# A change to a kernel

A Trainium2 kernel in raw Bass. Each change is traced through the code before it is run; then its result is given, and at the end why.

## The inputs

From the reference program:

~~~python
D_MODEL = 1024
BATCH = 1
SEQ = 1024
DEPTH = 1
CHUNK = 64
D_MIX = D_MODEL
D_A = D_MIX // 2
H_A = 4
C_A = D_A // H_A
MIX_BLOCK = 128
D_B = D_MIX - D_A
HEAD_DIM = 64
H_B = D_B // HEAD_DIM
KV_B = 2
GQA = H_B // KV_B
WINDOW = 128
WIN_CHUNKS = WINDOW // CHUNK
N_BUCKETS = 32
MAX_DISTANCE = 128
IN_WIDTH = 2 * D_A + D_B + 2 * KV_B * HEAD_DIM
D_FF = -(-8 * D_MODEL // (3 * 256)) * 256
EPS = 1e-6
NEG = -1e30
kernel_name = "hybrid_sgu_swa_sink_t5_trunk"
_drawn_inputs = setup_inputs
def setup_inputs(seed: int = 0) -> dict:
    key = jax.random.key(seed)
    ks = jax.random.split(key, 18)
    f32 = jnp.float32
    nrm = lambda k, shape, s: jax.random.normal(k, shape, f32) * s
    return {
        "x": nrm(ks[0], (BATCH, SEQ, D_MODEL), 1.0),
        "mix_norm_g": 1.0 + nrm(ks[1], (DEPTH, D_MODEL), 0.05),
        "w_in": nrm(ks[2], (DEPTH, D_MODEL, IN_WIDTH), D_MODEL ** -0.5),
        "sgu_ln_g": 1.0 + nrm(ks[3], (DEPTH, D_A), 0.05),
        "sgu_ln_b": nrm(ks[4], (DEPTH, D_A), 0.02),
        "sgu_w": nrm(ks[5], (DEPTH, H_A, MIX_BLOCK, MIX_BLOCK), MIX_BLOCK ** -0.5),
        "sgu_b": 1.0 + nrm(ks[6], (DEPTH, H_A, MIX_BLOCK), 0.1),
        "sinks": nrm(ks[7], (DEPTH, H_B), 0.5),
        "rel_bias": nrm(ks[8], (N_BUCKETS, H_B), 0.5),
        "group_norm_g": 1.0 + nrm(ks[9], (DEPTH, D_MIX), 0.05),
        "w_out": nrm(ks[10], (DEPTH, D_MIX, D_MODEL), D_MIX ** -0.5),
        "ffn_norm_g": 1.0 + nrm(ks[11], (DEPTH, D_MODEL), 0.05),
        "w_gate": nrm(ks[12], (DEPTH, D_MODEL, D_FF), D_MODEL ** -0.5),
        "w_up": nrm(ks[13], (DEPTH, D_MODEL, D_FF), D_MODEL ** -0.5),
        "w_down": nrm(ks[14], (DEPTH, D_FF, D_MODEL), D_FF ** -0.5),
        "final_norm_g": 1.0 + nrm(ks[15], (D_MODEL,), 0.05),
    }
def setup_inputs(seed=0):
    import zlib
    import numpy as np
    out = dict(_drawn_inputs(seed))
    spreads = {}
    factors = {'sgu_ln_g': 11.454, 'sgu_ln_b': 27.865, 'sinks': 46.696, 'sgu_b': 3.105}
    for name, (base, spread) in spreads.items():
        noise = np.random.default_rng([zlib.crc32(name.encode()), seed]).standard_normal(out[name].shape)
        drawn = base * np.exp(spread * noise) if base else spread * noise
        out[name] = __import__('jax').numpy.asarray(drawn.astype(out[name].dtype))
    for name, factor in factors.items():
        out[name] = (out[name] * factor).astype(out[name].dtype)
    return out
~~~

## The kernel

This version passes the check below. Parts that the changes do not touch are left out, as marked.

~~~python
import concourse.bass as bass
from concourse import mybir
from contextlib import ExitStack
def bucket_runs(chunk, window, n_buckets, max_distance):
    nb = n_buckets // 2
    exact = nb // 2
    assert max_distance == exact * 2 ** ((nb - exact) // 2)
    def bucket(rel):
        n = abs(rel)
        far = n if n < exact else min(exact + (n * n // (exact * exact)).bit_length() - 1, nb - 1)
        return (nb if rel > 0 else 0) + far
    runs = []
# ... lines 13 to 18 left out
def hybrid_trunk_layer(nc, x, xT, mix_gT, w_in, sgu_wT_in, gainsT, sgu_b, sinks, rel_bias,
# ... lines 20 to 23 left out
    ROWS, D = x.shape
    T = ROWS // P
    K = D // P
# ... lines 27 to 29 left out
    DH = (D - DA) // HB
    KV = 2
    G = HB // KV
    CH = 64
# ... lines 34 to 36 left out
    FT = w_gate.shape[1] // P
    IT = FT // 2
# ... lines 39 to 41 left out
    C = 512
    HT = T // 2
    assert T == 8 and K == 8 and HA == 4 and G == 4 and D == 2 * C and DA == C
# ... lines 45 to 56 left out
    xs = [at(f"xs{s}", 96 + 4 * s, [P, D]) for s in range(4)]
# ... lines 58 to 63 left out
    raw = [at(f"raw{s}", 160 + 4 * s, [P, D]) for s in range(2)]
# ... lines 65 to 75 left out
    PR = ("P1", "P2", "P6", "P5", "P7", "P3", "P4")
# ... lines 77 to 98 left out
    S = at("S", 16, [P, KV, 2, 2, WIN])
# ... lines 100 to 104 left out
    woA_hi, woA_lo = at("woA_hi", 64, [P, HA, D], F32R), at("woA_lo", 80, [P, HA, D], F32R)
    woB_hi, woB_lo = at("woB_hi", 32, [P, G, D], F32R), at("woB_lo", 48, [P, G, D], F32R)
    woB_raw = [at(f"woB_raw{j}", 128 + 4 * j, [P, D]) for j in range(4)]
    xr = [at(f"xr{s}", a, [P, D]) for s, a in enumerate((160, 164, 26))]
    x2n = at("x2n", 196.25, [P, D])
    ffn_gB = at("ffn_gB", 202, [P, D])
    x2_sq_last = at("x2_sq_last", 16, [P, D])
# ... lines 112 to 120 left out
    COMBO_HI.update(B11=B11[:, :, 0], B21=B21[:, :, 0])
    COMBO_LO.update(B11=B11[:, :, 1], B21=B21[:, :, 1])
# ... lines 123 to 125 left out
    w_l = {(p, m): at(f"{p}_lo{m}", LO_AT[p][m], [P, 4, P], F32R) for p in LO_AT for m in range(2)}
    w_h = {(p, m): at(f"{p}_hi{m}", HI_AT[p][m], [P, 4, P], F32R) for p in LO_AT for m in range(2)}
    A21s = [at(f"A21s{m}", 188 + 2 * m, [P, 4, P]) for m in range(2)]
    A22s = [at(f"A22s{m}", 192 + 2 * m, [P, 4, P]) for m in range(2)]
    A11x = [at(f"A11x{m}", 26 + 2 * m, [P, 4, P]) for m in range(2)]
    G1, G2, G5 = at("G1", 56, [P, C]), at("G2", 58, [P, C]), at("G5", 60, [P, C])
    U1 = [at("U1a", 62, [P, C]), at("U1b", 24, [P, C])]
    U2, U5, U4 = at("U2", 30, [P, C]), at("U5", 26, [P, C]), at("U4", 28, [P, C])
    Q1, Q2, Q4 = at("Q1", 196.25, [P, C]), at("Q2", 198.25, [P, C]), at("Q4", 160, [P, C])
    WQ = C // 2
    wd = at("wd", 162, [P, 4, WQ])
    SLOTS_AT = (128, 136, 144, 152, 64, 72, 80, 112, 120, 88, 96, 104)
    NSLOT = len(SLOTS_AT)
    ra = [at(f"ra{n}", a, [P, C]) for n, a in enumerate(SLOTS_AT)]
    ra_lo = [at(f"ra_lo{n}", a, [P, C], F32R) for n, a in enumerate(SLOTS_AT)]
    ra_hi = [at(f"ra_hi{n}", a + 2, [P, C], F32R) for n, a in enumerate(SLOTS_AT)]
    rb = [at(f"rb{n}", a + 4, [P, C]) for n, a in enumerate(SLOTS_AT)]
    rb_lo = [at(f"rb_lo{n}", a + 4, [P, C], F32R) for n, a in enumerate(SLOTS_AT)]
    rb_hi = [at(f"rb_hi{n}", a + 6, [P, C], F32R) for n, a in enumerate(SLOTS_AT)]
    Y = at("Y", 32, [P, T, D])
    fin_g = at("fin_g", 168, [P, D])
    junk = at("junk", 172, [P, D])
    c0 = [0]
    def cols(n):
        c0[0] += n
        assert c0[0] <= 256
        return small[:, c0[0] - n:c0[0]]
    gains = cols(NV)
    grp_g, ln_g, ln_b = gains[:, 0:K], gains[:, K:K + HA], gains[:, K + HA:NV]
    ssq_x, ms_x, rstd_x = cols(T), cols(T), cols(T)
    st_v, mv_v, ms_v, rstd_v = cols(6), cols(2 * T), cols(T), cols(T)
    ssqA, msA, rA = cols(T), cols(T), cols(T)
    ssqB, msB, rB = cols(T), cols(T), cols(T)
    sinks_rep, neg_sink = cols(HB), cols(HB)
    smax, neg_m, sink_d, den, sink_e, den_all, rden = (cols(HB) for _ in range(7))
    minus_half, mix_g = cols(T), cols(K)
    late = at("late", 207, [P, 64])
# ... lines 163 to 168 stand in the diff
    a_dram = {n: nc.dram_tensor(f"act_{n}", [IT, P, C], F32, kind="Internal") for n in ("A11", "A12", "A22", "S1", "S2", "S3", "S4")}
    wT_dram = nc.dram_tensor("w_down_T", [IT, 4, P, C], F32, kind="Internal")
    xt = x.rearrange("(t p) d -> t p d", p=P)
    assert tuple(xT.shape) == (2, K, P, C) and tuple(mix_gT.shape) == (P, K)
    ot = out.rearrange("(t p) d -> t p d", p=P)
    w_in_k = w_in.rearrange("(k p) n -> p k n", p=P)
    w_gate_k = w_gate.rearrange("(k p) n -> p k n", p=P)
    w_up_k = w_up.rearrange("(k p) n -> p k n", p=P)
    w_gu = (w_gate_k, w_up_k)
    w_down_f = w_down.rearrange("(f p) n -> f p n", p=P)
    COL = {"k": 2 * DA + HB * DH, "v": 2 * DA + HB * DH + KV * DH}
    ITEMS = ["k", "v"]
    UNITS = [(c, h) for c in ITEMS for h in range(2)]
    IN_A = {"P1": (0, 0), "P2": (0, 1), "P7": (1, 0), "P3": (0, 1), "P4": (1, 1)}
    IN_BANK_A, IN_BANK_B = (0, 1, 2, 7), (5, 6)
    IN_ORDER = {p: (2, 3, 0, 1) if p == "P4" else (0, 1, 2, 3) for p in PR}
    CORNER_ORDER = {p: (2, 3, 0, 1) if p in ("P2", "P4") else (0, 1, 2, 3) for p in PR}
    BLOCK = (32, 32, 16, 16)
    IN_SLOT = tuple(n * b for n in (4, 2, 3) for b in BLOCK)
    D_SCALED, D_SPLITS = {"D2": 0, "D1": 4, "D3": 8, "D4": 16}, ("D2", "D1", "D3", "D4")
    COPIED, ADDED, CORNERS = ("P1", "P6", "P5"), ("P2", "P5", "P7", "P3"), ("P2", "P7", "P3", "P4")
    CORNER = {"P2": (0, 1), "P7": (1, 0), "P3": (0, 0), "P4": (1, 1)}
    GATES = ((0, 1), (2, 1), (1, 0), (3, 0), (0, 0), (2, 0), (1, 1), (3, 1))
    GATE_U = (GP[:, 2], GP[:, 3], V[:, 2], V[:, 3], U[:, 2], U[:, 3], W[0][:], W[1][:])
    SQUARE_TO = (1, 0, 2, 3, 0, 3, 0, 3)
    YA_SUMS = ((1, 0, 2), (2, 3, 4), (2, 0, 5), (2, 3, 6), (1, 0, 7), (1, 3, 8))
    YA_ROWS = (2, 3, 4, 5, 0, 1, 6, 7)
    YA_TOTALS = ((V[:, 2], 4), (roots[1], 6))
    IN_PRODUCTS, W_SPLITS, W_SUMS, D_SPLIT, IN_COPIES, IN_ADDS = 32, 30, 16, 16, 12, 16
    def in_at(p, i):
        return 4 + 4 * PR.index(p) + IN_ORDER[p].index(i) + 1
    def in_split_at(p, i):
        return 2 + 4 * PR.index(p) + i + 1
    def copied_at(p, i):
        return 4 * COPIED.index(p) + i + 1
    def added_at(p, i):
        return 4 * ADDED.index(p) + i + 1
    def corner_at(p, i):
        return 4 + 4 * CORNERS.index(p) + CORNER_ORDER[p].index(i) + 1
    def in_bank(p, i):
        return IN_BANK_A[i] if p in ("P1", "P6", "P7", "P4") else IN_BANK_B[i % 2]
    OPENS = ("P1", "P2", "P5")
    ROWS_OF = {"P1": "B11", "P2": "B21", "P3": "B22", "P4": "T4", "P5": "T1", "P6": "T2", "P7": "T3"}
    IDX = {(p, m): 2 * n + m for n, p in enumerate(PR) for m in range(2)}
    NP = 2 * len(PR)
    PREP = [[("P1", 0), ("P1", 1), ("P2", 0), ("P6", 0), ("P2", 1), ("P6", 1)] + [(p, m) for p in ("P5", "P4", "P7", "P3") for m in range(2)]]
    PREP += [[(p, m) for p in ("P1", "P2", "P6", "P4", "P5", "P7", "P3") for m in range(2)]] * (IT - 1)
    SUMS = [[(n, m) for n in order for m in range(2)] for order in [("S1", "S2", "S4", "S3")] + [("S1", "S2", "S3", "S4")] * (IT - 1)]
    SUMS[1] = [(n, m) for m in range(2) for n in ("S1", "S2", "S3")] + [("S4", m) for m in range(2)]
    WD_AT = [[0]] + [[2 * i - 1, 2 * i] for i in range(1, IT - 1)] + [[2 * IT - 3, 2 * IT - 2, 2 * IT - 1]]
    OUT = [(0, 0), (0, 1)] + [u for r in range(T - 1) for u in ((r + 1, 0), (r + 1, 1), (r, 2), (r, 3))] + [(T - 1, 2), (T - 1, 3)]
    def out_at(r, n):
        return OUT.index((r, n)) + 1
    H2_BANK = {(r, kh): 7 for r in range(T) for kh in range(2)}
    H2_BANK.update({(T - 2, 1): 2, (T - 1, 0): 0, (T - 1, 1): 1})
    COMBOS = ("T1", "T3", "B22", "T4")
    BANK_A = ((3, 4), (2, 7))
    BANK_B, BANK_C = (5, 6), (0, 1)
    DOWN_BANK = {"P1": (2, 7, 5, 6), "P2": (3, 4, 0, 1)}
    DOWN_BANK.update(P6=DOWN_BANK["P1"], P7=DOWN_BANK["P1"], P4=DOWN_BANK["P1"], P5=DOWN_BANK["P2"], P3=DOWN_BANK["P2"])
    DOWN_A = {"P1": "A11", "P2": "A12", "P3": "S4", "P4": "A22", "P5": "S1", "P6": "S2", "P7": "S3"}
    DOWN_T = {"P5": 1, "P6": 3, "P7": 0, "P4": 2}
    DOWN_W = {"P1": (0, 0), "P2": (1, 0), "P3": (1, 1)}
    DOWN_Y = {"P1": (0, 0), "P2": (0, 0), "P6": (0, 1), "P5": (HT, 1), "P7": (HT, 1), "P3": (0, 1), "P4": (HT, 0)}
    STEPS = [(p, j) for p in PR for j in range(IT)]
    NSTEP = len(STEPS)
    AHEAD = 5
    def bank(i, p, m):
        return BANK_A[i % 2][m] if p in ("P1", "P6", "P7", "P4") else BANK_B[m] if p == "P2" else BANK_C[m]
    def summed_at(i, n, m):
        return W_SUMS + 8 * i + SUMS[i].index((n, m)) + 1
    def split_at(i, p, m):
        return W_SPLITS + NP * i + PREP[i].index((p, m)) + 1
    def done_at(i, p, m):
# ... lines 243 to 248 stand in the diff
        def sem(name):
            return ctx.enter_context(nc.semaphore(name))
        ident_set, ident_ready, consts_ready, zero_ready = (sem(n) for n in ("ident_set", "ident_ready", "consts_ready", "zero_ready"))
        wv0_in, rel_in, setup_in, ffng_in, fin_in = (
            sem(n) for n in ("wv0_in", "rel_in", "setup_in", "ffng_in", "fin_in"))
        bias_out, bias_in, rel_built = sem("bias_out"), sem("bias_in"), sem("rel_built")
        wT_ready, rowsum_done, Bc_ready, sinks_ready = (sem(n) for n in ("wT_ready", "rowsum_done", "Bc_ready", "sinks_ready"))
        x_in = [sem(f"x_in{s}") for s in range(4)]
        x_sq, x_mse, x_rstd, rstd_T, root_rows_ready, roots_out, roots_in, hT0_hi_ready, hT_hi_ready, hT_ready = (
            sem(n) for n in ("x_sq", "x_mse", "x_rstd", "rstd_T", "root_rows_ready", "roots_out", "roots_in", "hT0_hi_ready", "hT_hi_ready", "hT_ready"))
        block_in = [sem(f"block_in{k}") for k in range(K)]
        LOADED = [16 if k == 0 else 32 for k in range(K)]
        wv_hi_ready, wv_split = sem("wv_hi_ready"), sem("wv_split")
        va_done, v_ready, v_bn, v_stats, v_mse, v_rstd, vn_ready = (
            sem(n) for n in ("va_done", "v_ready", "v_bn", "v_stats", "v_mse", "v_rstd", "vn_ready"))
        raw_in = [sem(f"raw_in{s}") for s in range(2)]
        slot_in = [sem(f"slot_in{n}") for n in range(NSLOT)]
        d_scaled, d_summed = sem("d_scaled"), sem("d_summed")
        c_out = sem("c_out")
        mix_done, ya_mixed, u_ready, ya_gated, ya_hi_ready, ya_ready, ya_total, ya_squared, ya_summed, ssqA_ready, msA_ready, rA_ready = (
            sem(n) for n in ("mix_done", "ya_mixed", "u_ready", "ya_gated", "ya_hi_ready", "ya_ready", "ya_total", "ya_squared", "ya_summed",
                             "ssqA_ready", "msA_ready", "rA_ready"))
        vwin_T, vwin_ready, vshift_in = sem("vwin_T"), sem("vwin_ready"), sem("vshift_in")
        logits_done, s_added, s_max, negm_ready, sinkd_ready, p_ready, sinke_ready, den_ready, rden_ready, pn_ready = (
            sem(n) for n in ("logits_done", "s_added", "s_max", "negm_ready", "sinkd_ready", "p_ready", "sinke_ready",
                             "den_ready", "rden_ready", "pn_ready"))
        p_T, pT_ready, pv_done, ybraw_ready, yb_hi_ready, yb_ready, yb_squared, yb_summed, yb_halved, yb_T, yb_totalled, msB_ready, rB_ready = (
            sem(n) for n in ("p_T", "pT_ready", "pv_done", "ybraw_ready", "yb_hi_ready", "yb_ready", "yb_squared", "yb_summed", "yb_halved", "yb_T", "yb_totalled",
                             "msB_ready", "rB_ready"))
        wo_hi_ready, wo_split = sem("wo_hi_ready"), sem("wo_split")
        x2_stored = [sem(f"x2_stored{s}") for s in range(3)]
        out_done, out_added, x2_sq, ms2_ready, rstd2_ready, x2n_ready, h2_T, h2_ready = (
            sem(n) for n in ("out_done", "out_added", "x2_sq", "ms2_ready", "rstd2_ready", "x2n_ready", "h2_T",
                             "h2_ready"))
        A11_in, A12_in, A2_in = ([sem(f"{n}_in{m}") for m in range(2)] for n in ("A11", "A12", "A2"))
        w_hi_ready, w_split, w_summed = sem("w_hi_ready"), sem("w_split"), sem("w_summed")
# ... lines 285 to 290 left out
        y_in, step_hi, step_split, step_done, prod_out, y_added = (
            sem(n) for n in ("y_in", "step_hi", "step_split", "step_done", "prod_out", "y_added"))
        half_sq, half_mse = sem("half_sq"), sem("half_mse")
        x2n_half = sem("x2n_half")
        ssq_ready, fin_mse, fin_rstd, fin_ready, stored = (sem(n) for n in ("ssq_ready", "fin_mse", "fin_rstd", "fin_ready", "stored"))
        block = ctx.enter_context(nc.Block())
        @block.sync
        def _(sp):
# ... lines 299 to 308 left out
            def in_block(dst, i, f, kh, done):
                c, ks = 2 * (i % 2) + f, slice(4 * kh, 4 * kh + 4)
# ... lines 311 to 478 left out
            def step_load(s):
                p, j = STEPS[s]
                n = s % NSLOT
                if s >= NSLOT:
                    sp.wait_ge(step_done, s - NSLOT + 1)
# ... lines 484 to 493 left out
            for i in range(IT):
                last = i == IT - 1
# ... lines 496 to 516 left out
                if last:
                    sp.wait_ge(A11_out[0], 16 * (IT // 2 + 1))
                    sp.wait_ge(A11_out[1], 16 * (IT // 2))
# ... lines 520 to 529 left out
            sp.wait_ge(prod_done, done_at(IT - 1, "P7", 1))
            for n in (6, 7, 8):
                step_load(n)
            sp.wait_ge(prod_done, done_at(IT - 1, "P4", 1))
            for n in ("A12", "S1", "S2", "S3", "S4"):
                a_store(IT - 1, n)
# ... lines 536 to 538 left out
            sp.wait_ge(A12_S_out, 80 * IT)
            step_load(11)
            sp.wait_ge(x2_stored[2], 32)
            sp.wait_ge(A22_out, 16 * IT)
            for s in range(NSLOT, NSTEP):
                if s == 2 * IT:
                    sp.wait_ge(wd_out, 16 * 2 * IT)
                step_load(s)
                if s % 2 == 0 and s < NSLOT + 2 * T:
                    r = (s - NSLOT) // 2
                    sp.dma_start(Y[:, r, :], x2_dram.ap()[r]).then_inc(y_in if r < HT else fin_in, 16)
                if s == NSLOT + 2 * T:
                    sp.dma_start(fin_g[:], final_norm_g.partition_broadcast(P)).then_inc(fin_in, 16)
            n = 0
            for r in range(T):
                for cs in STORES[r]:
                    n += 1
                    sp.wait_ge(fin_ready, n if r < T - 1 else T + 1)
                    sp.dma_start(ot[r][:, cs], Y[:, r, cs]).then_inc(stored, 16)
            sp.wait_ge(stored, 16 * n)
        @block.gpsimd
        def _(pool):
# ... lines 561 to 565 left out
            def root(src, ms, dst, n, mse, done, value):
                nc.gpsimd.tensor_scalar(ms, src, 1.0 / n, EPS, ALU.mult, ALU.add).then_inc(mse, 1)
                pool.wait_ge(mse, value)
                nc.gpsimd.tensor_tensor(dst, ms, minus_half[:, 0:dst.shape[1]], ALU.pow).then_inc(done, 1)
            def x_roots(h):
                cs = slice(HT * h, HT * h + HT)
                pool.wait_ge(x_sq, HT * h + HT)
                root(ssq_x[:, cs], ms_x[:, cs], rstd_x[:, cs], D, x_mse, x_rstd, h + 1)
            def v_root(r):
                pool.wait_ge(v_stats, r + 1)
                nc.gpsimd.tensor_scalar(ms_v[:, r:r + 1], mv_v[:, 2 * r + 1:2 * r + 2], EPS, None, ALU.add).then_inc(v_mse, 1)
# ... lines 577 to 603 left out
            for i in range(4):
                pool.wait_ge(slot_in[8 + i], 2 * BLOCK[i])
                combine(s1[i][:], s1[i][:], stg[i][:], ALU.add).then_inc(w_summed, 1)
# ... lines 607 to 616 left out
            def gate(g):
# ... lines 618 to 621 left out
                slot = vn[:, h, HT * half:HT * half + HT].rearrange("p t n -> p (t n)")
                combine(slot, slot, GATE_U[g], ALU.mult).then_inc(ya_gated, 1)
            def ya_sum(n):
# ... lines 625 to 628 left out
                combine(V[:, dst], V[:, dst], V[:, src], ALU.add).then_inc(ya_summed, 1)
            def rootA(half):
                cs = slice(HT * half, HT * half + HT)
# ... lines 632 to 652 left out
            def w_sum(i, n, m):
                sub = nc.gpsimd.tensor_tensor
                if n == "S1":
# ... lines 656 to 658 left out
                    sub(w_r["P5", m][:], A21s[m][:], A22s[m][:], ALU.add).then_inc(w_summed, 1)
# ... lines 660 to 677 left out
            def yb_sums(r):
                pool.wait_ge(yb_squared, r + 1)
                nc.gpsimd.tensor_tensor(yb_sq[:, 0:2], yb_sq[:, 0:2], yb_sq[:, 2:4], ALU.add).then_inc(yb_halved, 1)
# ... lines 681 to 683 left out
                nc.gpsimd.tensor_tensor(yb_sum4[:], yb_sq[:, 0], yb_sq[:, 1], ALU.add).then_inc(yb_summed, 1)
            yb_sums(0)
            for r in range(T):
# ... lines 687 to 694 left out
                if r >= 1:
                    pool.wait_ge(x2_sq, r)
                    root(ssq2[:, r - 1:r], ms2[:, r - 1:r], rstd2[:, r - 1:r], D, ms2_ready, rstd2_ready, r)
# ... lines 698 to 712 left out
            def a_sums(i):
# ... lines 714 to 716 left out
                nc.gpsimd.tensor_tensor(Q1[:], U2[:], U5[:], ALU.add).then_inc(a_summed, 1)
# ... lines 718 to 728 left out
            root(ssq2[:, T - 1:T], ms2[:, T - 1:T], rstd2[:, T - 1:T], D, ms2_ready, rstd2_ready, T)
# ... lines 730 to 734 left out
            for i in range(IT):
# ... lines 736 to 739 left out
                if i + 1 < IT:
# ... lines 741 to 745 left out
            for r in range(HT):
                pool.wait_ge(ssq_ready, r + 1)
                root(ssq_f[:, r:r + 1], ms_f[:, r:r + 1], rstd_f[:, r:r + 1], D, fin_mse, fin_rstd, r + 1)
            pool.wait_ge(half_sq, HT)
            nc.gpsimd.tensor_scalar(ms_h, ssq_h, 1.0 / D, EPS, ALU.mult, ALU.add).then_inc(half_mse, 1)
            pool.wait_ge(half_mse, 1)
            for r in range(HT, T - 1):
                pool.wait_ge(ssq_ready, r + 1)
                nc.gpsimd.tensor_scalar(ms_f[:, r:r + 1], ssq_f[:, r:r + 1], 1.0 / D, ms_h[:, r - HT:r - HT + 1], ALU.mult, ALU.add).then_inc(fin_mse, 1)
                pool.wait_ge(fin_mse, r + 1)
                nc.gpsimd.tensor_tensor(rstd_f[:, r:r + 1], ms_f[:, r:r + 1], minus_half[:, 0:1], ALU.pow).then_inc(fin_rstd, 1)
            pool.wait_ge(fin_mse, T)
            nc.gpsimd.tensor_tensor(rstd_f[:, T - 1:T], ms_f[:, T - 1:T], minus_half[:, 0:1], ALU.pow).then_inc(fin_rstd, 1)
        @block.tensor
        def _(pe):
            mm = nc.tensor.matmul
            def split_mm(dst, lhs, rhs, start, stop, onto=False):
                mm(dst, lhs[0], rhs[0], start=start, stop=False, skip_group_check=onto)
                mm(dst, lhs[0], rhs[1], start=False, stop=False, skip_group_check=onto)
                return mm(dst, lhs[1], rhs[0], start=False, stop=stop, skip_group_check=onto)
            def gate_block(h, k):
# ... lines 767 to 769 left out
                for t in range(HT):
                    rows = slice(t * P, (t + 1) * P)
                    last = split_mm(ps[:, HT * h + t, :], (hT_hi[h][:, k, rows], hT_lo[h][:, k, rows]), (wv_hi[:, k], wv_lo[:, k]), k == 0, k == K - 1)
# ... lines 773 to 804 left out
            def unit(j):
# ... lines 806 to 810 left out
                for k in range(K):
                    last = split_mm(ps[:, j % 2, :], (w_hi[s][:, k], w_lo[s][:, k]), (hT_hi[half][:, k], hT_lo[half][:, k]), k == 0, k == K - 1)
                last.then_inc(prod_done, 1)
            IN_ROWS = {"P1": (hT_hi[1][:, 0:4], hT_lo[1][:, 0:4]), "P2": (hT_hi[1][:, 4:8], hT_lo[1][:, 4:8]), "P3": (hT_hi[0][:, 4:8], hT_lo[0][:, 4:8])}
            IN_ROWS.update({p: (D_hi[n][:], D_lo[n][:]) for p, n in (("P6", "D2"), ("P5", "D1"), ("P7", "D3"), ("P4", "D4"))})
            def in_product(p, i):
# ... lines 817 to 851 left out
                rows = IN_ROWS[p]
                for k in range(4):
                    last = split_mm(ps[:, in_bank(p, i), :], (hi[:, k], lo[:, k]), (rows[0][:, k], rows[1][:, k]), k == 0 and not onto, k == 3, onto)
# ... lines 855 to 892 left out
            def logits(r):
# ... lines 894 to 900 left out
                for ci in range(2):
                    c = 2 * r + ci
                    for tp in range(2):
                        for g in range(KV):
                            rows = slice(g * DH, (g + 1) * DH)
                            q = qT[r // HT][rows, c % (NCH // 2), 2 * tp:2 * tp + 2, :].rearrange("p t q -> p (t q)")
                            last = mm(ps[:, 3 + g, (2 * ci + tp) * P:(2 * ci + tp + 1) * P], q, kT[rows, c * CH:c * CH + WIN],
# ... lines 908 to 955 left out
            def out_unit(r, n):
# ... lines 957 to 973 left out
                cs = slice(h * C, (h + 1) * C)
                for k in range(4):
                    if n == 2 and r == 0:
                        pe.wait_ge(wo_split, HA + k + 1)
                    last = split_mm(ps[:, u % 3, :], (lhs[0][:, k, :], lhs[1][:, k, :]), (rhs[0][:, k, cs], rhs[1][:, k, cs]), k == 0, k == 3)
# ... lines 979 to 1025 left out
            def product(i, p, m):
# ... lines 1027 to 1034 left out
                        pe.wait_ge(silu_done, 4 * (i - 2) + 4)
                    if i >= 2 and m == 1:
                        pe.wait_ge(a_ready, 4 * (i - 2) + 4)
                    if i == 0 and m == 0:
                        pe.wait_ge(s_added, 2 * T + 1)
                    if i == 1:
                        pe.wait_ge(h2_ready, 2 * T)
                elif p == "P2":
                    if i:
                        pe.wait_ge(c_summed, IN_ADDS + 6 * (i - 1) + 1 + m)
                    elif m == 0:
                        pe.wait_ge(pT_ready, 2 * T)
                    else:
                        pe.wait_ge(yb_totalled, T)
                elif p == "P6":
                    pe.wait_ge(copied, IN_COPIES + 6 * i + 1 + m)
                elif p == "P5":
                    if i:
                        pe.wait_ge(c_summed, IN_ADDS + 6 * (i - 1) + 5 + m)
                    else:
                        pe.wait_ge(h2_ready, 2 * T)
                elif p == "P7":
                    pe.wait_ge(copied, IN_COPIES + 6 * i + 3 + m)
                elif p == "P3":
                    pe.wait_ge(copied, IN_COPIES + 6 * i + 5 + m)
                else:
                    pe.wait_ge(c_summed, IN_ADDS + 6 * i + 3 + m)
                dst = ps[:, bank(i, p, m), :].rearrange("p (t n) -> p t n", n=P)
                rows = ROWS_OF[p]
                for k in range(4):
                    last = split_mm(dst, (w_h[p, m][:, k], w_l[p, m][:, k]), (COMBO_HI[rows][:, :, k, :], COMBO_LO[rows][:, :, k, :]),
                                    k == 0 and p in OPENS, k == 3, p not in OPENS)
                last.then_inc(prod_done, 1)
            for i in range(IT):
                for p in PR:
                    for m in range(2):
                        product(i, p, m)
# ... lines 1072 to 1082 stand in the diff
                if j == 0:
                    if p == "P2":
                        pe.wait_ge(a_ready, 4 * IT)
                        pe.wait_ge(c_summed, IN_ADDS + 6 * IT)
                    if p not in ("P1", "P2"):
                        pe.wait_ge(y_added, HT * (PR.index(p) - 1))
                for n in range(HT):
                    last = down_tile(s, n, j == 0 and p in OPENS, j == IT - 1)
                    if n == HT - 1:
                        last.then_inc(step_done, 1)
# ... lines 1093 to 1105 stand in the diff
            def square(r):
                act_e.wait_ge(x_in[r % 4], 16 * (r // 4 + 1))
                actv(xs[r % 4][:], xs[r % 4][:], ACT.Square, accum_out=ssq_x[:, r:r + 1]).then_inc(x_sq, 1)
            def xT_block(h, k):
                act_e.wait_ge(block_in[k], LOADED[k] + 16 * h)
                actv(hT_hi[h][:, k, :], hT_raw[h][:, k, :], ACT.Copy, scale=mix_g[:, k:k + 1]).then_inc(hT_hi_ready, 1)
            def wv_block(k):
                if k == 0:
                    act_e.wait_ge(wv0_in, 32)
                else:
                    act_e.wait_ge(block_in[k], LOADED[k])
                actv(wv_hi[:, k, :], wv_raw[k // 2][:, k % 2, :], ACT.Copy).then_inc(wv_hi_ready, 1)
            def gated_rows(r):
                act_e.wait_ge(va_done, r + 1)
                act_e.wait_ge(x_rstd, r // HT + 1)
                if r >= 4:
                    act_e.wait_ge(vn_ready, r - 3)
                actv(v_sb[r % 4][:], ps[:, r, :], ACT.Gelu_apprx_tanh, scale=rstd_x[:, r:r + 1]).then_inc(v_ready, 1)
            def item(c):
                n = ITEMS.index(c)
                act_e.wait_ge(raw_in[n], 16)
                actv(w_hi[n][:].rearrange("p k n -> p (k n)"), raw[n][:], ACT.Copy).then_inc(w_hi_ready, 1)
            act_e.dma_start(mix_g, mix_gT).then_inc(wv0_in, 16)
            for k in range(K):
                wv_block(k)
                if k:
                    xT_block(0, k)
            for r in range(HT):
                xT_block(1, 2 * r)
                square(r)
                xT_block(1, 2 * r + 1)
            for r in range(HT):
                gated_rows(r)
            item("k")
            square(4)
            square(5)
            item("v")
# ... lines 1143 to 1444 left out
            def copy_product(i, n):
# ... lines 1446 to 1480 left out
                actv(dst[:], ps[:, bank(i, p, m), :], ACT.Copy).then_inc(copied, 1)
            def gate_silu(i, n):
# ... lines 1483 to 1486 left out
                else:
                    act_e.wait_ge(prod_done, done_at(i, "P4", 0))
                    act_e.wait_ge(a_ready, 4 * i + 2)
                    actv(G5[:], ps[:, bank(i, "P4", 0), :], ACT.Silu).then_inc(silu_done, 1)
            def step_to_hi(s):
                n = s % NSLOT
                act_e.wait_ge(slot_in[n], IN_SLOT[n] + 32 * (s // NSLOT + 1))
                actv(ra_hi[n][:], ra[n][:], ACT.Copy).then_inc(step_hi, 1)
                actv(rb_hi[n][:], rb[n][:], ACT.Copy).then_inc(step_hi, 1)
            for i in range(IT):
                nxt = i + 1 if i + 1 < IT else None
# ... lines 1498 to 1553 left out
            def row_square(r):
                if r < HT:
                    act_e.wait_ge(y_added, HT * (len(PR) - 2) + r + 1)
# ... lines 1557 to 1559 left out
                    actv(junk[:], Y[:, r, :], ACT.Square, accum_out=ssq_f[:, r:r + 1]).then_inc(ssq_ready, 1)
                else:
                    act_e.wait_ge(y_added, HT * (len(PR) - 1) + r - HT + 1)
                    act_e.wait_ge(ssq_ready, r)
                    actv(junk[:, 0:C], Y[:, r, 0:C], ACT.Square, accum_out=ssq_f[:, r:r + 1]).then_inc(ssq_ready, 1)
            for s in range(4, NSTEP):
                step_to_hi(s)
            for r in range(HT, T):
                act_e.wait_ge(y_added, HT * (len(PR) - 3) + r + 1 - HT)
                if r == HT:
                    act_e.wait_ge(prod_done, IN_PRODUCTS + NP * IT)
                    act_e.wait_ge(step_done, 1)
                else:
                    act_e.wait_ge(half_sq, r - HT)
                actv(junk[:, C:D], Y[:, r, C:D], ACT.Square, accum_out=ssq_h[:, r - HT:r - HT + 1]).then_inc(half_sq, 1)
            for r in range(T - 1):
                row_square(r)
            act_e.wait_ge(y_added, HT * len(PR))
            act_e.wait_ge(fin_rstd, T)
            actv(Y[:, T - 1, C:D], Y[:, T - 1, C:D], ACT.Copy, scale=rstd_f[:, T - 1:T]).then_inc(fin_ready, 1)
        @block.vector
        def _(dve):
            tt, ts, stt = nc.vector.tensor_tensor, nc.vector.tensor_scalar, nc.vector.scalar_tensor_tensor
            copy = nc.vector.tensor_copy
            def xT_lo(h, k):
# ... lines 1585 to 1588 left out
                stt(hT_lo[h][:, k, :], hT_raw[h][:, k, :], mix_g[:, k:k + 1], hT_hi[h][:, k, :].bitcast(F32), ALU.mult, ALU.subtract).then_inc(hT_ready, 1)
            def wv_block(k):
                dve.wait_ge(wv_hi_ready, k + 1)
                tt(wv_lo[:, k, :], wv_raw[k // 2][:, k % 2, :], wv_hi[:, k, :].bitcast(F32), ALU.subtract).then_inc(wv_split, 1)
# ... lines 1593 to 1599 left out
            def v_centre(r):
                dve.wait_ge(v_rstd, r + 1)
                ts(vn[:, :, r, :], v_sb[r % 4][:].rearrange("p (h n) -> p h n", h=HA), mv_v[:, 2 * r:2 * r + 1], rstd_v[:, r:r + 1], ALU.subtract, ALU.mult).then_inc(vn_ready, 1)
            def item(c):
                n = ITEMS.index(c)
                dve.wait_ge(w_hi_ready, n + 1)
                tt(w_lo[n][:].rearrange("p k n -> p (k n)"), raw[n][:], w_hi[n][:].rearrange("p k n -> p (k n)").bitcast(F32), ALU.subtract).then_inc(w_split, 1)
            def woA_piece(m):
# ... lines 1608 to 1610 left out
                stt(woA_lo[:, m, :], raw[m % 2][:], grp_g[:, m:m + 1], woA_hi[:, m, :].bitcast(F32), ALU.mult, ALU.subtract).then_inc(wo_split, 1)
            def setup_copies():
# ... lines 1613 to 1617 left out
                tt(sgu_lo[:], sgu_wT[:], sgu_hi[:].bitcast(F32), ALU.subtract).then_inc(wT_ready, 1)
            def offsets():
                dve.wait_ge(rowsum_done, 1)
                dve.wait_ge(setup_in, 64)
                for h in range(HA):
                    last = stt(Bc[:, h, :], ps[:, 3, h * P:(h + 1) * P], ln_b[:, h:h + 1], bsB[:, h, :], ALU.mult, ALU.add)
                last.then_inc(Bc_ready, 1)
                for ci in range(2):
                    for t2 in range(2):
                        rows = slice(t2 * CH, (t2 + 1) * CH)
                        last = ts(neg_sink[rows].rearrange("p (g c a) -> p g c a", g=KV, c=2)[:, :, ci, :],
                                  sinks_rep[rows].rearrange("p (g a b) -> p g a b", g=KV, a=2)[:, :, :, t2], -1.0, None, ALU.mult)
# ... lines 1630 to 1632 left out
            ts(hT_hi[0][:, 0, :], hT_raw[0][:, 0, :], mix_g[:, 0:1], None, ALU.mult).then_inc(hT0_hi_ready, 1)
# ... lines 1634 to 1653 left out
            def evict(j):
# ... lines 1655 to 1657 left out
                rows = slice(CH + half * C, CH + (half + 1) * C)
                if j == 0:
                    dve.wait_ge(zero_ready, 3)
                tt((kT if c == "k" else vT)[:, rows], ps[:, j % 2, :], roots[half][:], ALU.mult).then_inc(c_out, 1)
            def in_weight_lo(p, i):
# ... lines 1663 to 1665 left out
                tt(lo[:], src[:], hi[:].bitcast(F32), ALU.subtract).then_inc(w_split, 1)
            def d_to_lo(n, k):
# ... lines 1668 to 1670 left out
                tt(D_lo[n][:, k], D_raw[n][:, k], D_hi[n][:, k].bitcast(F32), ALU.subtract).then_inc(combo_ready, 1)
            def ya_mix(m):
# ... lines 1673 to 1676 left out
                stt(vn[:, h, HT * half:HT * half + HT], ps[:, MIX_BANK[m % 2], :].rearrange("p (t n) -> p t n", n=P), ln_g[:, h:h + 1],
                    Bc[:, h, :].unsqueeze(1).to_broadcast([P, HT, P]), ALU.mult, ALU.add).then_inc(ya_mixed, 1)
            def product_add(p, i):
# ... lines 1680 to 1684 left out
                tt(dst[:, i], ps[:, in_bank(p, i), :], dst[:, i], ALU.add).then_inc(c_summed, 1)
            def corner(p, i):
# ... lines 1687 to 1693 left out
                if i < 2:
# ... lines 1695 to 1699 left out
                    stt(qT[half][:, :, 2 * i + f, :], src.rearrange(chunks, q=CH), SCALE, roots[half][:].rearrange(chunks, q=CH), ALU.mult, ALU.mult).then_inc(c_out, 1)
                else:
                    tt(GATE_U[2 * CORNERS.index(p) + i - 2], src, roots[half][:], ALU.mult).then_inc(c_out, 1)
            def ya_lo_rows(g):
                h, half = GATES[g]
                rows = slice(HT * half, HT * half + HT)
                dve.wait_ge(ya_hi_ready, YA_ROWS.index(g) + 1)
                tt(ya[:, rows, 1, h, :], vn[:, h, rows], ya[:, rows, 0, h, :].bitcast(F32), ALU.subtract).then_inc(ya_ready, 1)
            def ya_sum(n):
# ... lines 1709 to 1711 left out
                tt(roots[1][:] if n == 5 else V[:, dst], V[:, dst], V[:, src], ALU.add).then_inc(ya_summed, 1)
            def ya_total_sums(half):
                dve.wait_ge(ya_total, half + 1)
                nc.vector.tensor_reduce(ssqA[:, HT * half:HT * half + HT], ps[:, 7, :].rearrange("p (t n) -> p t n", n=P), AX.X, ALU.add).then_inc(ssqA_ready, 1)
# ... lines 1716 to 1792 left out
            def add_bias(r):
# ... lines 1794 to 1799 left out
                for g in range(KV):
                    last = tt(S[:, g].rearrange("p c a j -> p c (a j)"), ps[:, 3 + g, :].rearrange("p (c n) -> p c n", c=2),
                              bias[:, g].rearrange("p a j -> p (a j)").unsqueeze(1).to_broadcast([P, 2, 2 * WIN]), ALU.add)
# ... lines 1803 to 1809 left out
            def maxima(r):
                nc.vector.tensor_reduce(smax, S[:].rearrange("p g c a j -> p (g c a) j"), AX.X, ALU.max).then_inc(s_max, 1)
                dve.wait_ge(s_max, r + 1)
                stt(neg_m, smax, -1.0, neg_sink, ALU.mult, ALU.min).then_inc(negm_ready, 1)
                dve.wait_ge(negm_ready, r + 1)
                tt(sink_d, neg_m, neg_sink, ALU.subtract).then_inc(sinkd_ready, 1)
            def normal_probs(r):
                dve.wait_ge(p_ready, r + 1)
                dve.wait_ge(sinke_ready, r + 1)
                tt(den_all, den, sink_e, ALU.add).then_inc(den_ready, 1)
# ... lines 1820 to 1823 left out
                tt(flat, flat, rden.unsqueeze(2).to_broadcast([P, HB, WIN]), ALU.mult).then_inc(pn_ready, 1)
            def yb_lo(r):
                dve.wait_ge(yb_hi_ready, r + 1)
                tt(yb[r % 2][:, 1], yb_raw[:], yb[r % 2][:, 0].bitcast(F32), ALU.subtract).then_inc(yb_ready, 1)
            def yb_totals(r):
                dve.wait_ge(yb_T, r + 1)
                nc.vector.tensor_reduce(ssqB[:, r:r + 1], ps[:, 6, 0:P], AX.X, ALU.add).then_inc(yb_totalled, 1)
            def woB_piece(t):
# ... lines 1832 to 1834 left out
                stt(woB_lo[:, t, :], woB_raw[IN_ORDER["P4"][t]][:], grp_g[:, HA + t:HA + t + 1], woB_hi[:, t, :].bitcast(F32), ALU.mult, ALU.subtract).then_inc(wo_split, 1)
            def add_out(r, n):
                u, h = out_at(r, n) - 1, n % 2
                cs = slice(h * C, (h + 1) * C)
# ... lines 1839 to 1847 left out
                stt(xr[r % 3][:, cs], ps[:, u % 3, :], scale, xr[r % 3][:, cs], ALU.mult, ALU.add).then_inc(out_added, 1)
            def norm_x2(r):
# ... lines 1850 to 1854 left out
                if r == T - 1:
                    stt(x2n[:, 0:C], xr[r % 3][:, 0:C], rstd2[:, r:r + 1], ffn_gB[:, 0:C], ALU.mult, ALU.mult).then_inc(x2n_half, 1)
                    stt(x2n[:, C:D], xr[r % 3][:, C:D], rstd2[:, r:r + 1], ffn_gB[:, C:D], ALU.mult, ALU.mult).then_inc(x2n_ready, 1)
                    return
                stt(x2n[:], xr[r % 3][:], rstd2[:, r:r + 1], ffn_gB[:], ALU.mult, ALU.mult).then_inc(x2n_ready, 1)
            def h2_lo(r, kh):
                flat = "p k n -> p (k n)"
                if r < HT:
                    dve.wait_ge(combo_raw, 2 * r + kh + 1)
                    hi, lo = ((B11, B21)[kh][:, r, hl].rearrange(flat) for hl in range(2))
                    tt(lo, ps[:, 7, :], hi.bitcast(F32), ALU.subtract).then_inc(h2_ready, 1)
# ... lines 1866 to 1869 left out
                if kh == 0:
                    tt(T1, ps[:, H2_BANK[r, kh], :], T1, ALU.subtract).then_inc(h2_ready, 1)
                else:
                    dve.wait_ge(h2_ready, 2 * r + (r < T - 1))
                    tt(T2, ps[:, H2_BANK[r, kh], :], T1, ALU.subtract).then_inc(T2_raw, 1)
# ... lines 1875 to 1877 left out
                    tt(T4, T4, T2, ALU.subtract).then_inc(T4_raw, 1)
            def h2_T3(r):
                T3 = T23_raw[:, r - HT, 1].rearrange("p k n -> p (k n)")
                dve.wait_ge(combo_raw, 2 * r + 2)
                tt(T3, ps[:, H2_BANK[r, 1], :], T3, ALU.subtract).then_inc(h2_ready, 1)
            def T2_to_lo(t):
# ... lines 1884 to 1886 left out
                tt(T23_lo[:, t, 0].rearrange(flat), T23_raw[:, t, 0].rearrange(flat), COMBO_HI["T2"][:, t].rearrange(flat).bitcast(F32),
                   ALU.subtract).then_inc(combo_ready, 1)
            def combo_to_lo(n):
                c = "p t k n -> p t (k n)"
                dve.wait_ge(combo_hi, D_SPLIT + HT + COMBOS.index(n) + 1)
                tt(COMBO_LO[n].rearrange(c), COMBO_RAW[n].rearrange(c), COMBO_HI[n].rearrange(c).bitcast(F32), ALU.subtract).then_inc(combo_ready, 1)
            def weight_lo(i, p, m):
# ... lines 1894 to 1903 left out
                tt(w_l[p, m][:], src[:], w_h[p, m][:].bitcast(F32), ALU.subtract).then_inc(w_split, 1)
# ... lines 1905 to 1984 left out
            def sum_product(i, n):
# ... lines 1986 to 1990 left out
                tt(dst[:], ps[:, bank(i, p, m), :], dst[:], ALU.add).then_inc(c_summed, 1)
            def gate(i, n):
                dve.wait_ge(silu_done, 4 * i + n + 1)
                if n < 3:
                    u = (U1[i % 2], U5, U2)[n]
                    dve.wait_ge(c_summed, IN_ADDS + 6 * i + 2 * n + 2)
                    tt(u[:], (G1, G5, G2)[n][:], u[:], ALU.mult).then_inc(a_ready, 1)
                else:
# ... lines 1999 to 2004 left out
                    tt(U4[:], ps[:, bank(i, "P4", 1), :], G5[:], ALU.mult).then_inc(a_ready, 1)
            def step_to_lo(s):
                n = s % NSLOT
                dve.wait_ge(step_hi, 2 * s + 1)
                tt(ra_lo[n][:], ra[n][:], ra_hi[n][:].bitcast(F32), ALU.subtract)
                dve.wait_ge(step_hi, 2 * s + 2)
                tt(rb_lo[n][:], rb[n][:], rb_hi[n][:].bitcast(F32), ALU.subtract).then_inc(step_split, 1)
            for i in range(IT):
                nxt = i + 1 if i + 1 < IT else None
# ... lines 2014 to 2064 left out
                    gate(i, 3)
                    weight_lo(nxt, "P6", 1)
                else:
                    step_to_lo(0)
                    sum_product(i, 4)
                    step_to_lo(1)
                    sum_product(i, 5)
                    gate(i, 2)
                    step_to_lo(2)
                    gate(i, 3)
                    step_to_lo(3)
            def add_product(q, n):
                p = PR[q]
                r0, h = DOWN_Y[p]
                cs = slice(h * C, (h + 1) * C)
                if q == len(PR) - 1 or n < HT - 1:
                    dve.wait_ge(prod_out, (HT - 1) * q + n + 1)
                else:
                    dve.wait_ge(step_done, IT * (q + 1))
                if q == 0 and n == 0:
                    dve.wait_ge(y_in, 16 * HT)
                if p == "P5" and n == 0:
                    dve.wait_ge(fin_in, 16 * HT + 16)
                if q:
                    dve.wait_ge(y_added, HT * q)
                tt(Y[:, r0 + n, cs], ps[:, DOWN_BANK[p][n], :], Y[:, r0 + n, cs], ALU.add).then_inc(y_added, 1)
            def final(r):
                dve.wait_ge(fin_rstd, r + 1)
                for cs in STORES[r][:1]:
                    stt(Y[:, r, cs], Y[:, r, cs], rstd_f[:, r:r + 1], fin_g[:, cs], ALU.mult, ALU.mult).then_inc(fin_ready, 1)
            for s in range(4, NSTEP):
                step_to_lo(s)
                q = (s - AHEAD) // IT
                if (s - AHEAD) % IT == 0 and 0 < q < len(PR) - 1:
                    for n in range(HT):
                        add_product(q - 1, n)
            for n in range(HT):
# ... lines 2102 to 2118 stand in the diff
    import numpy as _np
    import concourse.bacc as _bacc
    from concourse import mybir as _mybir
    from concourse.bass_utils import run_bass_kernel_spmd as _run
    nc = _bacc.Bacc("TRN2", target_bir_lowering=False, num_devices=1)
    arrays, args = {}, []
    x, g = _np.asarray(inputs["x"]), _np.asarray(inputs["mix_norm_g"])
    laid = {"xT": x.reshape(2, x.shape[1] // 2, -1, 128).transpose(0, 2, 3, 1), "mix_gT": g.reshape(-1, 128).T}
    laid["sgu_wT"] = _np.asarray(inputs["sgu_w"])[0].transpose(2, 0, 1)
    group_g = _np.asarray(inputs["group_norm_g"]).reshape(2, -1)
    columns = [group_g[0].reshape(-1, 128).T, group_g[1].reshape(2, -1, 64).transpose(0, 2, 1).reshape(128, -1)]
    columns += [_np.asarray(inputs[n]).reshape(-1, 128).T for n in ("sgu_ln_g", "sgu_ln_b")]
    laid["gainsT"] = _np.concatenate(columns, axis=1)
    for name in _INS:
        a = _np.ascontiguousarray(laid[name] if name in laid else inputs[name])
        if name not in laid and name not in ("rel_bias", "final_norm_g"):
            a = a.reshape(a.shape[1:])
        arrays[f"in_{name}"] = a
        args.append(nc.dram_tensor(f"in_{name}", a.shape, _mybir.dt.from_np(a.dtype), kind="ExternalInput").ap())
    shape = arrays["in_x"].shape
    out = nc.dram_tensor("out_0", shape, _mybir.dt.float32, kind="ExternalOutput").ap()
    hybrid_trunk_layer(nc, *args, out)
    r = _run(nc, [arrays], core_ids=[0])
    return r.results[0]["out_0"].reshape((1,) + shape)
~~~

## The check

Each version is built for the chip and then run in the instruction-level simulator with its race detector on. The run must end, and the outputs must be finite and agree with the reference within bounds. A version can fail by a data race, a semaphore race, a deadlock, NaN or inf, wrong values, a read of memory that it has not written, or a refusal by the build. The simulator fills memory that was never written with NaN and refuses most reads of bytes that still belong to an earlier tile. The race detector takes semaphore waits and drains, with what follows from them, as order. Queue order serves between TensorE's matmuls and transposes, except in the row-tile case below; on another engine it does not order a compute instruction's write after an earlier compute instruction's read, whatever the distance. It also counts as data races, when nothing orders them, two engines on one PSUM bank and 32-partition quadrant, reads included; two matmuls from different row tiles of one tiling mode into one bank and quadrant; and two Pool instructions in which different Q7 cores both read or both write the same 16 partitions, the cores being counted from each operand's start partition. A wait on an engine's compute instruction covers its earlier compute instructions. Most reads of SBUF or PSUM bytes last written under another tensor's name are refused, padding included.

## Change 1, to the kernel above

~~~diff
--- before.py
+++ after.py
@@ -163,6 +163,7 @@
     ssq2, ms2, rstd2 = late[:, 0:T], late[:, T:2 * T], late[:, 2 * T:3 * T]
     ssq_f, ms_f, rstd_f = late[:, 3 * T:4 * T], late[:, 4 * T:5 * T], late[:, 5 * T:6 * T]
     ssq_h, ms_h = late[:, 6 * T:6 * T + HT], late[:, 6 * T + HT:7 * T]
+    ms_a = late[:, 7 * T:7 * T + 1]
     bias_dram = nc.dram_tensor("bias_by_offset", [CH, HB, KW], F32, kind="Internal")
     root_dram = nc.dram_tensor("row_roots", [T, P], F32, kind="Internal")
     x2_dram = nc.dram_tensor("x2_rows", [T, P, D], F32, kind="Internal")
@@ -243,6 +244,7 @@
         return IN_PRODUCTS + NP * i + IDX[p, m] + 1
     WARM = 15
     ROOT_BANK, MIX_BANK = 2, (3, 4)
+    HALVED, LAST_BANK, LAST_HALVES = 3, DOWN_BANK["P3"][0], (slice(0, C // 2), slice(C // 2, C))
     STORES = [[slice(0, D)]] * (T - 1) + [[slice(0, C), slice(C, D)]]
     with ExitStack() as ctx:
         ps = ctx.enter_context(nc.psum_tensor("ps", [P, 8, C], F32))
@@ -1072,11 +1074,11 @@
                         if i == 0 and p == "P1":
                             h2_transposed(T - 2 + m, 0)
                             h2_transposed(T - 2 + m, 1)
-            def down_tile(s, n, start, stop):
+            def down_tile(s, n, start, stop, bank=None, cols=slice(0, C)):
                 p, j = STEPS[s]
                 rows = slice(n * P, (n + 1) * P)
                 slot = s % NSLOT
-                return split_mm(ps[:, DOWN_BANK[p][n], :], (ra_hi[slot][:, rows], ra_lo[slot][:, rows]), (rb_hi[slot][:], rb_lo[slot][:]), start, stop, p not in OPENS)
+                return split_mm(ps[:, DOWN_BANK[p][n] if bank is None else bank, cols], (ra_hi[slot][:, rows], ra_lo[slot][:, rows]), (rb_hi[slot][:, cols], rb_lo[slot][:, cols]), start, stop, p not in OPENS)
             for s in range(NSTEP - IT):
                 p, j = STEPS[s]
                 pe.wait_ge(step_split, s + 1)
@@ -1093,13 +1095,21 @@
                     elif j == IT - 1:
                         last.then_inc(prod_out, 1)
             for n in range(HT):
-                for s in range(NSTEP - IT, NSTEP):
+                for s in range(NSTEP - IT, NSTEP if n < HT - 1 else NSTEP - HALVED):
                     if n == 0:
                         pe.wait_ge(step_split, s + 1)
                         if s == NSTEP - IT:
                             pe.wait_ge(y_added, HT * (len(PR) - 2))
                     last = down_tile(s, n, False, s == NSTEP - 1)
-                last.then_inc(prod_out, 1)
+                if n < HT - 1:
+                    last.then_inc(prod_out, 1)
+            for s in range(NSTEP - HALVED, NSTEP):
+                last = down_tile(s, HT - 1, False, s == NSTEP - 1, cols=LAST_HALVES[0])
+            last.then_inc(step_done, 1)
+            pe.wait_ge(y_added, HT * (len(PR) - 1))
+            for s in range(NSTEP - HALVED, NSTEP):
+                last = down_tile(s, HT - 1, s == NSTEP - HALVED, s == NSTEP - 1, LAST_BANK, LAST_HALVES[1])
+            last.then_inc(prod_out, 1)
         @block.scalar
         def _(act_e):
             actv = nc.scalar.activation
@@ -2102,17 +2112,23 @@
                 add_product(len(PR) - 2, n)
             for r in range(HT):
                 final(r)
-            for n in range(HT):
+            for n in range(HT - 1):
                 add_product(len(PR) - 1, n)
-                if n == HT - 1:
-                    dve.wait_ge(y_added, HT * len(PR) + 1)
-                    dve.wait_ge(half_mse, 1)
-                    dve.wait_ge(fin_mse, T - 1)
-                    nc.vector.tensor_tensor_reduce(junk[:, C:D], Y[:, T - 1, 0:C], Y[:, T - 1, 0:C], 1.0 / D, ms_h[:, HT - 1:HT], ALU.mult, ALU.add, ms_f[:, T - 1:T]).then_inc(fin_mse, 1)
                 final(HT + n)
-                if n == HT - 2:
-                    dve.wait_ge(half_mse, 1)
-                    tt(Y[:, T - 1, C:D], Y[:, T - 1, C:D], fin_g[:, C:D], ALU.mult).then_inc(y_added, 1)
+            dve.wait_ge(half_mse, 1)
+            tt(Y[:, T - 1, C:D], Y[:, T - 1, C:D], fin_g[:, C:D], ALU.mult).then_inc(y_added, 1)
+            a, b = LAST_HALVES
+            dve.wait_ge(step_done, IT * (len(PR) - 1) + 1)
+            tt(Y[:, T - 1, 0:C], ps[:, DOWN_BANK[PR[-1]][HT - 1], :], Y[:, T - 1, 0:C], ALU.add).then_inc(y_added, 1)
+            dve.wait_ge(y_added, HT * len(PR) + 1)
+            dve.wait_ge(fin_mse, T - 1)
+            nc.vector.tensor_tensor_reduce(junk[:, C:C + C // 2], Y[:, T - 1, a], Y[:, T - 1, a], 1.0 / D, ms_h[:, HT - 1:HT], ALU.mult, ALU.add, ms_a).then_inc(half_mse, 1)
+            dve.wait_ge(prod_out, (HT - 1) * (len(PR) - 1) + HT)
+            tt(Y[:, T - 1, b], ps[:, LAST_BANK, b], Y[:, T - 1, b], ALU.add).then_inc(y_added, 1)
+            dve.wait_ge(y_added, HT * len(PR) + 2)
+            dve.wait_ge(half_mse, 2)
+            nc.vector.tensor_tensor_reduce(junk[:, C + C // 2:D], Y[:, T - 1, b], Y[:, T - 1, b], 1.0 / D, ms_a, ALU.mult, ALU.add, ms_f[:, T - 1:T]).then_inc(fin_mse, 1)
+            final(T - 1)
 _INS = ["x", "xT", "mix_gT", "w_in", "sgu_wT", "gainsT", "sgu_b", "sinks", "rel_bias",
         "w_out", "ffn_norm_g", "w_gate", "w_up", "w_down", "final_norm_g"]
 def kernel(**inputs):
~~~

### Trace

1. The hunks in order.
- `ms_a = late[:, 7 * T:7 * T + 1]`: a new column 56 of `late`.
- `HALVED = 3`, `LAST_BANK = DOWN_BANK["P3"][0]` = 3, `LAST_HALVES` = columns 0:256 and 256:512.
- `down_tile` gains `bank` and `cols`, applied to the `ps` output and to `rb_hi`/`rb_lo`.
- PE tail: row n = 3 of P4 runs full width up to step `NSTEP - HALVED`. The last three steps then run as half 0 into the old bank (`step_done`) and, after a `y_added` wait, as half 1 into bank 3 (`prod_out`).
- DVE tail: the loop covers n = 0..2. The last row becomes one full add, a reduce into `ms_a` (`half_mse`), a half add, a second reduce into `ms_f` (`fin_mse`), then `final(T - 1)`.

2. Sizes. D_FF = 2816, so FT = 22, IT = 11 and NSTEP = 77. P4 is `PR[6]`, covering steps 66..76, and the last three are 74, 75, 76. `DOWN_BANK["P4"]` = (2, 7, 5, 6), so row 3 uses bank 6. P3 uses (3, 4, 0, 1).
`late` has 64 columns: `ssq_h` is 48:52, `ms_h` is 52:56 and `ms_a` is 56:57. There is no overlap among the printed views, and no growth.

3. Does the split sum equal the old one? Bank 6 holds the running P1+P6+P7 sum, with P4 added at `start` False. Steps 66..73 go in at full width and 74..76 into columns 0:256 only. Bank 3 columns 256:512 receive steps 74..76.
DVE adds all of bank 6 to `Y[:, T - 1, 0:C]`, then `ps[:, LAST_BANK, b]` to `Y[:, T - 1, b]`, with b = 256:512 on both sides. `DOWN_Y["P4"]` = (HT, 0) gives row 4+3 = 7, columns 0:C, which matches. Each term is counted once.

4. Does bank 3 start clean? The first half-1 call is s = 74, with `s == NSTEP - HALVED` True, so `split_mm` sets `start` on its first matmul only. The Trainium skill's PSUM page says that this clears the written bits of the bank in the quadrants written, then overwrites; the next eight matmuls accumulate. M is 128, so all four quadrants are covered.
Old P5+P3 data in columns 0:256 stays, but only `b` is read. Bank 6 is not cleared by this, being another bank.

5. Is anyone still reading bank 3 when PE clears it? The last reader is `add_product(5, 0)`, which makes `y_added` 21. PE first executes `pe.wait_ge(y_added, HT * (len(PR) - 1))` = 24, reached when all four P3 rows are added. Those adds need `prod_out` 16..18 and `step_done` 66, both produced before P4's tail, so PE cannot block itself. Bank 3 is free. ACT's printed tail reads no PSUM.

6. Do PE and DVE meet on bank 6? DVE waits `step_done` >= 11*6+1 = 67. Steps 0..65 give 66, and the half-0 last matmul gives 67. Matmuls complete in order per the TensorE page, so the full-width writes to columns 256:512 are finished too. PE then writes only bank 3 while DVE reads bank 6. No collision.
The bank 6 right half ends with a `stop=False` matmul. P4 passes `p not in OPENS` = True as `skip_group_check`, and the PSUM page allows a synchronised read of a partial sum. `last_mm` has no effect on data.

7. Counts. `prod_out`: six products times 3 is 18, rows 0..2 of P4 give 19, 20, 21, and half 1 gives 22. `add_product(6, n)` waits 19, 20, 21, and the new wait is 3*6+4 = 22. These agree.
Other users of `step_done`: SP waits at most 76-12+1 = 65, DVE at most 66 in `add_product`, and ACT waits 1. One extra increment from the same engine meets none of them early.

8. Operands of the repeated steps: could slots for 74..76 be overwritten between half 0 and half 1? No load follows s = 76. `step_split` waits for all of 66..76 are made at n == 0, before both halves. The slices `rb_hi[slot][:, cols]` are 256 wide, contiguous, F32R, and the output is within one bank.

9. `y_added` by hand: 24 after P3; 25, 26, 27 for rows 4..6; 28 for the gain multiply of `Y[:, 7, C:D]`; 29 for the full add; 30 for the half add. DVE waits 29 before the first reduce and 30 before the second. ACT waits 25..27 in `row_square` and 28 before its Copy, which is the gain multiply as before. All increments are DVE's in order.

10. The first new add no longer carries the `y_added` >= 24 wait, but `add_product(6, 0)` made that wait earlier. What wrote `Y[:, 7, 0:C]` before? `DOWN_Y` has only P4 there, so it is the DMA, covered by the `fin_in` wait at P5, n = 0. Closed.
The half add reads `Y` columns written by the full add, after the wait for 29. The first reduce reads only `Y[..., a]`, so the half add does not write under it.

11. `half_mse`: Pool increments to 1 and waits 1. DVE waits 1, then increments to 2. Could DVE's increment race with Pool's wait? DVE first waits `fin_mse` >= 7. Pool raises that to 7 only after its own `pool.wait_ge(half_mse, 1)`. Ordered. The DVE wait for 2 can be met only when both have come.
`fin_mse`: 4 from `root`, 3 from Pool's loop, then 8 from the second reduce. Pool's wait for T = 8 fits.

12. The chain of values. The first reduce starts from `ms_h[:, 3]` (sum of right-half squares / D + EPS) and gives `ms_a`; the second starts from `ms_a` and gives `ms_f[:, 7]`. `dve.wait_ge(half_mse, 2)` stands between that write and the scalar read. The VectorE page warns that a same-engine read-after-write needs this, and it is present. `ms_a` is written before its only read, under the name `late`.

13. `junk`: the reduces write 512:768 and 768:1024. ACT wrote `junk[:, C:D]` in the half squares and all of `junk` for rows 0..3. `fin_mse` >= 7 follows `ssq_ready` 7, after every ACT write there. The two reduces are disjoint.

14. `final(T - 1)` writes `Y[:, 7, 0:C]` after both reduces read it. The second reduce is ordered by `fin_mse` 8, Pool's pow, `fin_rstd` 8 and DVE's wait; the first by `half_mse` 2. `fin_ready` totals 7 from rows 0..6, 1 here and 1 from ACT, so SP's wait for T+1 = 9 holds. ACT's increment needs `fin_rstd` 8, which comes after rows 0..6 finished, so it cannot stand in for one of their counts.

15. Legality. The adds have one PSUM input and fp32 data. The reduces read two SBUF inputs at the same partition start, as the replaced one did. `a, b` are local names used only in the printed tail; the `bank` parameter shadows a helper that `down_tile` does not call.

16. No fault found. The riskiest new access is the `start` write into bank 3, closed by `pe.wait_ge(y_added, HT * (len(PR) - 1))`. The next is the chained scalar `ms_a`, closed by `dve.wait_ge(half_mse, 2)`. The forecast is a pass.

Verdict before the run: it passes the check (chance of passing: 91 in 100).

### Result

The version passed the check. It also gave the right result on a Trainium2 chip.

## Why change 1 passed

A near version failed with a data race:

~~~text
PsumBankConflict: PSUM bank conflict (core 0): DVE READ(ps) and the earlier PE WRITE(ps) both use PSUM bank 6, partitions 0-31, and nothing orders them: the earlier instruction is PE instruction #4090 and engine DVE is only synchronized with PE instructions through #4081.
Prior Instruction I-6943 :  PE Matmult out=[dt.float32@ps_set+3328:[[4096, 128], [1, 256]]] in=[dt.float32r@rb_hi4_315_set+256:[[512, 128], [1, 256]], dt.float32r@ra_lo4_267_set+384:[[512, 128], [1, 128]]] start_tensor_calc=False stop_tensor_calc=True tile_size=(128, 128) tile_position=(0, 0)  update:S[prod_out]++1
[cut]
~~~

From that version to this one:

~~~diff
--- before.py
+++ after.py
@@ -245,5 +245,5 @@
     WARM = 15
     ROOT_BANK, MIX_BANK = 2, (3, 4)
-    HALVED, LAST_HALVES = 3, (slice(0, C // 2), slice(C // 2, C))
+    HALVED, LAST_BANK, LAST_HALVES = 3, DOWN_BANK["P3"][0], (slice(0, C // 2), slice(C // 2, C))
     STORES = [[slice(0, D)]] * (T - 1) + [[slice(0, C), slice(C, D)]]
     with ExitStack() as ctx:
@@ -1075,9 +1075,9 @@
                             h2_transposed(T - 2 + m, 0)
                             h2_transposed(T - 2 + m, 1)
-            def down_tile(s, n, start, stop, cols=slice(0, C)):
+            def down_tile(s, n, start, stop, bank=None, cols=slice(0, C)):
                 p, j = STEPS[s]
                 rows = slice(n * P, (n + 1) * P)
                 slot = s % NSLOT
-                return split_mm(ps[:, DOWN_BANK[p][n], cols], (ra_hi[slot][:, rows], ra_lo[slot][:, rows]), (rb_hi[slot][:, cols], rb_lo[slot][:, cols]), start, stop, p not in OPENS)
+                return split_mm(ps[:, DOWN_BANK[p][n] if bank is None else bank, cols], (ra_hi[slot][:, rows], ra_lo[slot][:, rows]), (rb_hi[slot][:, cols], rb_lo[slot][:, cols]), start, stop, p not in OPENS)
             for s in range(NSTEP - IT):
                 p, j = STEPS[s]
@@ -1105,8 +1105,9 @@
                     last.then_inc(prod_out, 1)
             for s in range(NSTEP - HALVED, NSTEP):
-                last = down_tile(s, HT - 1, False, s == NSTEP - 1, LAST_HALVES[0])
+                last = down_tile(s, HT - 1, False, s == NSTEP - 1, cols=LAST_HALVES[0])
             last.then_inc(step_done, 1)
+            pe.wait_ge(y_added, HT * (len(PR) - 1))
             for s in range(NSTEP - HALVED, NSTEP):
-                last = down_tile(s, HT - 1, False, s == NSTEP - 1, LAST_HALVES[1])
+                last = down_tile(s, HT - 1, s == NSTEP - HALVED, s == NSTEP - 1, LAST_BANK, LAST_HALVES[1])
             last.then_inc(prod_out, 1)
         @block.scalar
@@ -2119,10 +2120,10 @@
             a, b = LAST_HALVES
             dve.wait_ge(step_done, IT * (len(PR) - 1) + 1)
-            tt(Y[:, T - 1, a], ps[:, DOWN_BANK[PR[-1]][HT - 1], a], Y[:, T - 1, a], ALU.add).then_inc(y_added, 1)
+            tt(Y[:, T - 1, 0:C], ps[:, DOWN_BANK[PR[-1]][HT - 1], :], Y[:, T - 1, 0:C], ALU.add).then_inc(y_added, 1)
             dve.wait_ge(y_added, HT * len(PR) + 1)
             dve.wait_ge(fin_mse, T - 1)
             nc.vector.tensor_tensor_reduce(junk[:, C:C + C // 2], Y[:, T - 1, a], Y[:, T - 1, a], 1.0 / D, ms_h[:, HT - 1:HT], ALU.mult, ALU.add, ms_a).then_inc(half_mse, 1)
             dve.wait_ge(prod_out, (HT - 1) * (len(PR) - 1) + HT)
-            tt(Y[:, T - 1, b], ps[:, DOWN_BANK[PR[-1]][HT - 1], b], Y[:, T - 1, b], ALU.add).then_inc(y_added, 1)
+            tt(Y[:, T - 1, b], ps[:, LAST_BANK, b], Y[:, T - 1, b], ALU.add).then_inc(y_added, 1)
             dve.wait_ge(y_added, HT * len(PR) + 2)
             dve.wait_ge(half_mse, 2)
~~~

The place most likely to break is PSUM bank 6. DVE reads all of `ps[:, DOWN_BANK[PR[-1]][HT - 1], :]` after `step_done` reaches 67, while PE goes on with the second half.

In the near version that second half also went to bank 6. The message's PE write at `ps_set+3328` is 6*512 + 256, the right half of bank 6, with `update:S[prod_out]++1`. DVE is synchronized through #4081 and the write is #4090: nine matmuls later, which is three steps of three. The DVE read is likely the left-half add. Its different columns do not help, because the PSUM page and the checker's rules both count a conflict per bank and quadrant.

Here those nine matmuls go to `LAST_BANK` = 3, so bank 6 gets no PE write after the `step_done` increment. Two lines make bank 3 usable. `pe.wait_ge(y_added, HT * (len(PR) - 1))` waits for 24, after DVE's last P3 read. `s == NSTEP - HALVED` sets `start` at step 74, clearing the written bits so the old P5 and P3 sum is overwritten. DVE reads bank 3 only after `prod_out` reaches 22.

The kernel before the change had no overlap, since row 3's only increment came after its last matmul. The chip run gave the right result.

The trace in hindsight. The forecast was right. Step 6 decided it: "PE then writes only bank 3 while DVE reads bank 6", with the `step_done` count of 67. Steps 4 and 5 supplied the other two needs, the clearing `start` and the wait for 24. The recount agrees: 77 steps, `prod_out` 22, `y_added` 28, 29 and 30, `fin_mse` 8, `fin_ready` 9. The pass settles the step 6 doubt about reading bank 6 after a matmul with `stop` False, and the chained scalar of step 12. Step 13's claim on ACT's writes to `junk` looks at `row_square`, of which three lines are left out; the printed waits carry it.

To carry over. When a matmul group is split by columns so that another engine can read the first part early, and nothing orders that read against the later matmuls, check that the later matmuls write another PSUM bank. Then check that this bank's last reader is waited for and that its first new matmul carries `start`.
